# Finer-grained hand-off of the updated x between the two layers: column-block residual updates, rescaling and transposes at the layer boundary

A Trainium2 kernel in raw Bass, reviewed for correctness before it was run.

## The reference

~~~python
import math
import jax, jax.numpy as jnp
from jax import lax
import numpy as np
D_MODEL = 2048
BATCH = 1
SEQ = 256
DEPTH = 2
EXPAND = 2
W_MIX = EXPAND * D_MODEL
W_CONV = W_MIX // 2
CONV_GROUPS = 16
CONV_WIDTH = 3
N_RET_HEADS = 8
W_RET = W_MIX - W_CONV
RET_DV = W_RET // N_RET_HEADS
RET_DK = RET_DV // 2
W_QK = N_RET_HEADS * RET_DK
RET_CHUNK = 128
ROPE_THETA = 10000.0
NORM_EPS = 1e-6
W_IN_SPLITS = (W_CONV, W_CONV, W_CONV, W_CONV, W_QK, W_QK, W_RET, W_RET)
W_IN_TOTAL = sum(W_IN_SPLITS)
kernel_name = "hybrid_shortconv_retention_parallel_heads"
def _rmsnorm(x, gain):
    xf = x.astype(jnp.float32)
    y = xf * lax.rsqrt(jnp.mean(xf * xf, axis=-1, keepdims=True) + NORM_EPS)
    return (y * gain.astype(jnp.float32)).astype(x.dtype)
def _rope(t, positions):
    half = t.shape[-1] // 2
    inv_freq = ROPE_THETA ** (-jnp.arange(half, dtype=jnp.float32) / half)
    ang = positions.astype(jnp.float32)[..., None] * inv_freq
    cos, sin = jnp.cos(ang)[:, :, None, :], jnp.sin(ang)[:, :, None, :]
    tf = t.astype(jnp.float32)
    t1, t2 = tf[..., :half], tf[..., half:]
    return jnp.concatenate([t1 * cos - t2 * sin, t1 * sin + t2 * cos], axis=-1)
def _causal_short_conv(u, w):
    s = u.shape[1]
    up = jnp.pad(u, ((0, 0), (CONV_WIDTH - 1, 0), (0, 0)))
    return sum(w[k] * up[:, k:k + s] for k in range(CONV_WIDTH))
def _retention_chunkwise(q, k, v):
    b, s, h, dk = q.shape
    dv = v.shape[-1]
    n = s // RET_CHUNK
    log_gamma = jnp.log(1.0 - 2.0 ** (-5.0 - jnp.arange(h, dtype=jnp.float32)))
    idx = jnp.arange(RET_CHUNK, dtype=jnp.float32)
    diff = idx[:, None] - idx[None, :]
    decay_in = jnp.where(diff[None] >= 0,
                         jnp.exp(jnp.maximum(diff, 0.0)[None] * log_gamma[:, None, None]), 0.0)
    zeta = jnp.exp((RET_CHUNK - 1 - idx)[:, None] * log_gamma[None])
    xi = jnp.exp((idx + 1.0)[:, None] * log_gamma[None])
    gamma_chunk = jnp.exp(RET_CHUNK * log_gamma)
    qc = q.reshape(b, n, RET_CHUNK, h, dk)
    kc = k.reshape(b, n, RET_CHUNK, h, dk)
    vc = v.reshape(b, n, RET_CHUNK, h, dv)
    scores = jnp.einsum('bnihd,bnjhd->bnhij', qc, kc) * decay_in[None, None]
    inner = jnp.einsum('bnhij,bnjhe->bnihe', scores, vc)
    kv = jnp.einsum('bnjhd,bnjhe->bnhde', kc * zeta[None, None, :, :, None], vc)
    def step(state, kv_i):
        return gamma_chunk[None, :, None, None] * state + kv_i, state
    _, states_prev = lax.scan(step, jnp.zeros((b, h, dk, dv), jnp.float32), jnp.moveaxis(kv, 1, 0))
    states_prev = jnp.moveaxis(states_prev, 0, 1)
    cross = jnp.einsum('bnihd,bnhde->bnihe', qc, states_prev) * xi[None, None, :, :, None]
    return (inner + cross).reshape(b, s, h, dv)
def _head_groupnorm(y, gain):
    mu = jnp.mean(y, axis=-1, keepdims=True)
    var = jnp.mean(jnp.square(y - mu), axis=-1, keepdims=True)
    yn = (y - mu) * lax.rsqrt(var + NORM_EPS)
    return yn.reshape(y.shape[0], y.shape[1], -1) * gain.astype(jnp.float32)
def _mixer_layer(x, c, positions, norm_pre, norm_post, w_ada, b_ada, w_in, conv_w, gn_gain, w_out):
    b, s, _ = x.shape
    mod = jax.nn.silu(c) @ w_ada + b_ada
    shift, scale, gate = jnp.split(mod, 3, axis=-1)
    h = _rmsnorm(x, norm_pre) * (1.0 + scale[:, None, :]) + shift[:, None, :]
    z = h @ w_in
    offs = list(np.cumsum(W_IN_SPLITS)[:-1])
    gb, gcin, u, g_c, q, k, v, g_r = jnp.split(z, offs, axis=-1)
    y_conv = gb * _causal_short_conv(gcin * u, conv_w)
    y_conv = y_conv * jax.nn.silu(g_c)
    q = _rope(q.reshape(b, s, N_RET_HEADS, RET_DK), positions)
    k = _rope(k.reshape(b, s, N_RET_HEADS, RET_DK), positions) * (RET_DK ** -0.5)
    v = v.reshape(b, s, N_RET_HEADS, RET_DV).astype(jnp.float32)
    ret = _head_groupnorm(_retention_chunkwise(q, k, v), gn_gain).astype(x.dtype)
    y_ret = ret * jax.nn.silu(g_r)
    o = jnp.concatenate([y_conv, y_ret], axis=-1) @ w_out
    return x + gate[:, None, :] * _rmsnorm(o, norm_post)
def setup_inputs(seed: int = 0) -> dict:
    key = jax.random.key(seed)
    ks = jax.random.split(key, 12)
    f32 = jnp.float32
    x = jax.random.normal(ks[0], (BATCH, SEQ, D_MODEL), f32)
    c = jax.random.normal(ks[1], (BATCH, D_MODEL), f32)
    offset = jax.random.randint(ks[2], (BATCH, 1), 0, 1024, dtype=jnp.int32)
    positions = jnp.arange(SEQ, dtype=jnp.int32)[None, :] + offset
    norm_pre = 1.0 + 0.05 * jax.random.normal(ks[3], (DEPTH, D_MODEL), f32)
    norm_post = 1.0 + 0.05 * jax.random.normal(ks[4], (DEPTH, D_MODEL), f32)
    w_ada = 0.1 * D_MODEL ** -0.5 * jax.random.normal(ks[5], (DEPTH, D_MODEL, 3 * D_MODEL), f32)
    b_ada = 0.01 * jax.random.normal(ks[6], (DEPTH, 3 * D_MODEL), f32)
    w_in = D_MODEL ** -0.5 * jax.random.normal(ks[7], (DEPTH, D_MODEL, W_IN_TOTAL), f32)
    conv_w = CONV_WIDTH ** -0.5 * jax.random.normal(ks[8], (DEPTH, CONV_WIDTH, W_CONV), f32)
    gn_gain = 1.0 + 0.05 * jax.random.normal(ks[9], (DEPTH, W_RET), f32)
    w_out = W_MIX ** -0.5 * jax.random.normal(ks[10], (DEPTH, W_MIX, D_MODEL), f32)
    return {"x": x, "c": c, "positions": positions, "norm_pre": norm_pre, "norm_post": norm_post,
            "w_ada": w_ada, "b_ada": b_ada, "w_in": w_in, "conv_w": conv_w,
            "gn_gain": gn_gain, "w_out": w_out}
def reference(x, c, positions, norm_pre, norm_post, w_ada, b_ada, w_in, conv_w, gn_gain, w_out):
    for l in range(DEPTH):
        x = _mixer_layer(x, c, positions, norm_pre[l], norm_post[l], w_ada[l], b_ada[l],
                         w_in[l], conv_w[l], gn_gain[l], w_out[l])
    return x
_drawn_inputs = setup_inputs
def setup_inputs(seed=0):
    import zlib
    import numpy as np
    out = dict(_drawn_inputs(seed))
    spreads = {}
    factors = {'norm_pre': 6.423, 'norm_post': 8.0, 'b_ada': 3.971, 'gn_gain': 200.0}
    for name, (base, spread) in spreads.items():
        noise = np.random.default_rng([zlib.crc32(name.encode()), seed]).standard_normal(out[name].shape)
        drawn = base * np.exp(spread * noise) if base else spread * noise
        out[name] = __import__('jax').numpy.asarray(drawn.astype(out[name].dtype))
    for name, factor in factors.items():
        out[name] = (out[name] * factor).astype(out[name].dtype)
    return out
~~~

## The kernel before

This version passed the check below.

Parts that the change does not touch are left out, as marked.

~~~python
import math
from collections import namedtuple
from contextlib import ExitStack
from itertools import chain
import numpy as np
import concourse.bass as bass
from concourse import mybir
F32 = mybir.dt.float32
F32R = mybir.dt.float32r
I32 = mybir.dt.int32
ALU = mybir.AluOpType
ACT = mybir.ActivationFunctionType
P = 128
D = 2048
S = 256
LAYERS = 2
KT = D // P
NT = S // P
W_CONV = 2048
HEADS = 8
DK, DV = 128, 256
HALF = DK // 2
W_QK = HEADS * DK
CONV_K = 3
EPS = 1e-6
COL_GB, COL_GC, COL_U, COL_G = 0, W_CONV, 2 * W_CONV, 3 * W_CONV
COL_Q = 4 * W_CONV
COL_V = COL_Q + 2 * W_QK
COL_GR = COL_V + HEADS * DV
BLK = 512
TILES = BLK // P
CK = 4
GROUPS = KT // CK
TURNS = 4
NB = D // BLK
OUT_CH = 2 * D // (CK * P)
SLOTS = 4
RING = 4
COL = 32
SQUARE = 32
QK, VV, GR, GC, UU, GG, GB = range(7)
BLOCKS = 7
BLOCK_COL = {VV: COL_V, GR: COL_GR, GC: COL_GC, UU: COL_U, GG: COL_G, GB: COL_GB}
OUT_ORDER = (0, 1, 2, 4, 5, 6, 7, 3)
PRM_B, PRM_PRE, PRM_GN, PRM_C, PRM_CW = 0, 96, 128, 160, 176
PRM = 272
FRONT_GROUPS = ((0, 2), (2, 2), (4, 4), (8, 4), (12, 4))
LAST_GROUP = len(FRONT_GROUPS) - 1
EARLY, EARLY_AFTER = (QK, VV, GR), 1
Chunk = namedtuple("Chunk", "out l j b g q first last k0 halves")
# ... lines 51 to 72 left out
CH = chunk_table()
AT_IN = {(c.l, c.j, c.b, c.g): n for n, c in enumerate(CH) if not c.out}
AT_OUT = {(c.l, c.j, c.g): n for n, c in enumerate(CH) if c.out}
FRONT = len(FRONT_GROUPS) * BLOCKS + len(EARLY)
HALVES = [sum(c.halves for c in CH[:n]) for n in range(len(CH) + 1)]
SPILL = 2
PART_NO, FIN_NO = {}, {}
for c in CH[:FRONT]:
    if c.g == 0:
        PART_NO[c.j, c.b] = len(PART_NO) + 1
    else:
        FIN_NO[c.g, c.b] = len(FIN_NO) + 1
NEXT = AT_IN[1, 0, 0, 0]
BY_TILES = [(AT_OUT[l, NB - 1, OUT_CH - 2], AT_OUT[l, NB - 1, OUT_CH - 1]) for l in range(LAYERS)] + [(NEXT, NEXT + 1)]
IN_RING = [(n, h) for n, c in enumerate(CH) if n != NEXT for h in range(c.halves)]
RING_NO = {nh: u for u, nh in enumerate(IN_RING)}
UNITS = [(0, g, half, None) for g in range(GROUPS) for half in range(2)]
UNITS += [(1, g, half, i) for i in range(NT) for g in range(2) for half in range(2)]
UNITS += [(1, g, half, None) for g in range(2, GROUPS) for half in range(2)]
UNIT = {u: k for k, u in enumerate(UNITS)}
COLUMNS = [(0, g, None) for g in range(len(FRONT_GROUPS))]
COLUMNS += [(1, g, i) for i in range(NT) for g in range(2)] + [(1, g, None) for g in (2, 3)]
COLUMN = {u: k for k, u in enumerate(COLUMNS)}
FRONT_CHUNKS = [(2 * g + part, kc) for g, (_, tiles) in enumerate(FRONT_GROUPS) for part in range(2)
                for kc in range(tiles)]
FRONT_FIRST = 2 * FRONT_GROUPS[0][1]
FRONT_BLOCKS = 2 * len(FRONT_GROUPS)
FRONT_VECTOR = {k: () for k in range(6)}
FRONT_VECTOR.update({6: (1, 3), 7: (1,), 8: (1, 3), 9: (1,)})
FRONT_LOAD = {2: 2, 4: 2, 7: 2, 9: 2, 11: 2, 14: 2, 16: 2, 18: 2, 21: 2, 22: 2, 24: 2, 25: 2, 28: 2, 29: 2}
FRONT_USE = {1: ((2, 0), (2, 1)), 3: ((3, 0), (3, 1)), 7: ((4, 0), (4, 1)), 9: ((4, 2), (4, 3)),
# ... lines 104 to 108 left out
FRONT_ROW = {2: 2, 4: 3, 10: 4, 15: 5, 20: 6, 21: 7, 27: 8, 28: 9}
FRONT_SUM = {2: 2, 4: 3, 10: 4, 21: 7, 28: 9}
FRONT_SUM_AMID = {15: 5, 21: 6, 28: 8}
FRONT_MOD = {3: (2,), 5: (3,), 11: (4,), 16: (5,), 22: (6, 7), 29: (8, 9)}
FRONT_H = {6: 1, 23: 3, 30: 4}
FRONT_H_AMID = {17: 2}
Steps_at = namedtuple("Steps_at", "rope radd trq qkt v scores p inner stats sgr yn mult tr yrhi yrlo"
                      " gcopy cu back tap sg gate ymul trg yhi ylo")
USUAL = Steps_at(rope=5, radd=6, trq=6, qkt=8, v=9, scores=7, p=9, inner=9, stats=11, sgr=13, yn=13, mult=14,
                 tr=14, yrhi=16, yrlo=17, gcopy=17, cu=21, back=22, tap=(22, 24, 25), sg=25, gate=29,
                 ymul=30, trg=30, yhi=32, ylo=33)
FIRST = Steps_at(rope=2, radd=3, trq=4, qkt=6, v=3, scores=6, p=8, inner=9, stats=11, sgr=7, yn=13, mult=13,
                 tr=17, yrhi=19, yrlo=20, gcopy=99, cu=8, back=9, tap=(11, 14, 15), sg=9, gate=10,
                 ymul=17, trg=21, yhi=23, ylo=24)
SECOND = USUAL._replace(gcopy=14, cu=18, back=19, tap=(19, 21, 22), sg=22, gate=26, ymul=27, trg=27, yhi=29, ylo=30)
ALL_TURNS = LAYERS * TURNS
MOST = 112
# ... lines 126 to 129 left out
ADA = [(part, g) for g in range(GROUPS) for part in (1, 0)]
ADA_CHUNKS = [[base(t) + s for s in at] for t, at in (
    (1, (11, 12, 15, 16)), (1, (20, 22, 23, 24)), (2, (3, 4, 7, 8)), (2, (12, 15, 16, 17)),
    (2, (20, 21, 23, 26)), (3, (1, 3, 4, 7)), (3, (10, 12, 13, 15)), (3, (18, 20, 21, 23)))]
ADA_SUM = [base(t) + s for t, s in ((1, 18), (1, 24), (2, 10), (2, 18), (2, 27), (3, 8), (3, 16), (3, 24))]
GATE_CHUNKS, GATE_SUM, GATE_AT = (0, 2, 4, 5), 6, 7
# ... lines 136 to 156 left out
LOADS = load_table()
RINGS = {True: [what for what in LOADS if what[0] == "front"], False: [what for what in LOADS if what[0] != "front"]}
PLACE = {what: i for ring in RINGS.values() for i, what in enumerate(ring)}
# ... lines 160 to 167 left out
STAGED = stage_values()
def build(nc, x, c, positions, norm_pre, norm_post, w_ada, b_ada, w_in, conv_w, gn_gain, w_out,
          consts, decay, out):
    ctx = ExitStack()
    with ctx:
        top = [-(-nc.sbuf_base // 64) * 64]
        def place(name, shape, dt=F32, at=None):
            offset = top[0] if at is None else at
            t = nc.alloc_sbuf_tensor_at(name, shape, dt, offset=offset)
# ... lines 177 to 184 left out
        def sem(name):
            return ctx.enter_context(nc.semaphore(name))
# ... lines 187 to 239 left out
        c_cols, _ = place("c_cols", [P, KT, COL], F32, at_r4)
        def wide(t):
            return t[:, :, :].rearrange("p a s -> p (a s)")
        def tok(t):
            return wide(t).rearrange("p (i n) -> p i n", i=NT)
        def psum(name):
            return ctx.enter_context(nc.psum_tensor(name, [P, NT, BLK], F32))
        Z = [psum("Z0"), psum("Z1")]
        A, B = psum("A"), psum("B")
# ... lines 249 to 399 left out
        def w_free(n, h):
# ... lines 401 to 405 left out
            return HALVES[m] + k + 1
        def unit_tiles(half):
            return range(4) if half is None else range(2 * half, 2 * half + 2)
        def tokens(i):
# ... lines 410 to 419 left out
        def _(sp):
            def rows_of(w, kc):
                return w[kc * CK * P:(kc + 1) * CK * P, :].rearrange("(a p) n -> p a n", p=P)
            for i in range(NT):
                sp.dma_start(xt[:, i, :], x[0, i * P:(i + 1) * P, :]).then_inc(s_x, 16)
            for what in LOADS:
                kind, n, kc = what
                ring, i = RINGS[kind == "front"], PLACE[what]
                slot = i % SLOTS
                if i >= SLOTS:
                    was, m, k = ring[i - SLOTS]
                    if was == "w":
                        sp.wait_ge(s_lo, HALVES[m + 1])
                    elif was == "front":
                        sp.wait_ge(s_fv if on_vector(m, k) else s_front, front_done(m, k))
                    else:
                        before = sum(a in ("ada", "gate") for a, _, _ in ring[:i - SLOTS])
                        sp.wait_ge(s_adac, before + 1)
                dst = stage[:, slot, :, :]
                if kind == "front":
                    k0, tiles = FRONT_GROUPS[n // 2]
                    at, rows_ = front_rows_of(n, kc)
                    col = (1 - n % 2) * D + k0 * P
                    src = w_ada[0, at * P:(at + rows_) * P, col:col + tiles * P].rearrange("(a p) n -> p a n", p=P)
                    sp.dma_start(front_tile(n, kc)[0], src).then_inc(s_fstage[slot], 16)
                elif kind == "ada":
                    part_, g = ADA[n]
                    col = part_ * D + g * BLK
                    sp.dma_start(dst, rows_of(w_ada[1, :, :], kc)[:, :, col:col + BLK]).then_inc(s_stage[slot], 16)
                elif kind == "gate":
                    col = 2 * D + (n % NB) * BLK
                    sp.dma_start(dst, rows_of(w_ada[n // NB, :, :], kc)[:, :, col:col + BLK])\
                        .then_inc(s_stage[slot], 16)
                else:
                    ch = CH[n]
                    if ch.out:
                        src = rows_of(w_out[ch.l, :, :], OUT_ORDER[ch.g])[:, :, ch.j * BLK:(ch.j + 1) * BLK]
                        sp.dma_start(dst, src).then_inc(s_stage[slot], 16)
                    else:
                        tiles = 2 * ch.halves
                        src = w_in[ch.l, ch.k0 * P:(ch.k0 + tiles) * P, :].rearrange("(a p) n -> p a n", p=P)
                        if ch.b == QK:
                            for part_ in range(2):
                                col = COL_Q + part_ * W_QK + ch.j * 2 * DK
                                sp.dma_start(dst[:, 0:tiles, part_ * 2 * DK:(part_ + 1) * 2 * DK],
                                             src[:, :, col:col + 2 * DK]).then_inc(s_stage[slot], 16)
                        else:
                            col = BLOCK_COL[ch.b] + ch.j * BLK
                            sp.dma_start(dst[:, 0:tiles, :], src[:, :, col:col + BLK]).then_inc(s_stage[slot], 16)
                    if n == 4:
                        sp.dma_start(dec[:, :, :], decay[0, :, :, :]).then_inc(s_dec, 16)
                    for t in turn_of(n):
                        if n - base(t) == steps(t).p + 6 and t < ALL_TURNS - 1:
                            sp.wait_ge(s_p, t + 1)
                            sp.dma_start(dec[:, :, :], decay[(t + 1) % TURNS, :, :, :]).then_inc(s_dec, 16)
            for i in range(NT):
                for piece in range(2):
                    sp.wait_ge(s_xn, 4 + 2 * i + piece + 1)
                    cols = slice(piece * D // 2, (piece + 1) * D // 2)
                    sp.dma_start(out[0, i * P:(i + 1) * P, cols], xt[:, i, cols]).then_inc(s_out, 16)
            sp.wait_ge(s_out, 16 * 2 * NT)
        @block.scalar
        def _(act):
            N = nc.scalar
            def cast(n, h):
                if h == 0:
                    act.wait_ge(s_stage[slot_of(n)], STAGED["w", n, 0])
                if w_free(n, h):
                    act.wait_ge(s_pe, w_free(n, h))
                N.copy(w_bufs(n, h)[0], stage[:, slot_of(n), 2 * h:2 * h + 2, :]).then_inc(s_hi, 1)
            def h_unit(l, g, half, i):
                group = g if l else max(m for m, (k0, _) in enumerate(FRONT_GROUPS) if k0 <= 4 * g + 2 * half)
                act.wait_ge(s_ga, len(FRONT_GROUPS) * l + group + 1)
                act.wait_ge(s_xt, COLUMN[l, group, i] + 1)
                if GROUPS * l + g >= 2:
                    before = GROUPS * l + g - 2
                    act.wait_ge(s_h, group_units(before // GROUPS, before % GROUPS))
                for t in unit_tiles(half):
                    k = 4 * g + t
                    src = xt_bank(l, g)[:, :, t * P:(t + 1) * P]
                    dst = tmp_buf(g)[:, t, :].rearrange("p (i n) -> p i n", i=NT)
                    if i is not None:
                        src, dst = src[:, i, :], dst[:, i, :]
                    ins = N.activation(dst, src, ACT.Identity, bias=mod[:, l, k:k + 1], scale=ga[:, l, k:k + 1])
                ins.then_inc(s_tmp, 1)
                if l == 0:
                    act.wait_ge(s_tmp, UNIT[l, g, half, i] + 1)
                    k = unit_tiles(half)
                    N.copy(H[:, CK * g + k.start:CK * g + k.stop, 0:S], tmp_buf(g)[:, k.start:k.stop, :])\
                        .then_inc(s_hhi, 1)
            def h_full(l, k0, tiles):
                for k in range(k0, k0 + tiles, 2):
                    h_unit(l, k // 4, k % 4 // 2, None)
            def x_scaled(g):
                if g == 0:
                    act.wait_ge(s_pow, 1)
                else:
                    act.wait_ge(s_xt, COLUMN[0, g - 1, None] + 1)
                k0, tiles = FRONT_GROUPS[g]
                for i in range(NT):
                    ins = N.activation(v_sb[:, i, 0:P * tiles], xt[:, i, P * k0:P * (k0 + tiles)], ACT.Copy,
                                       scale=rs2[:, NT + i:NT + i + 1])
                ins.then_inc(s_xs, 1)
            def x_scaled_late(dst, tiles, cols):
                act.wait_ge(s_pow, 5)
                act.wait_ge(s_xn, 2 if cols.start == 0 else 2 * NT)
                act.wait_ge(s_cv, TURNS)
                for k, i in enumerate(tiles):
                    n = cols.stop - cols.start
                    ins = N.activation(wide(dst)[:, k * n:(k + 1) * n], xt[:, i, cols], ACT.Copy,
                                       scale=rs2[:, NT + i:NT + i + 1])
                ins.then_inc(s_xs, 1)
            def square(l, nb, i):
                if i == 0:
                    act.wait_ge(s_o0, NB * l + nb + 1)
                else:
                    act.wait_ge(s_pe, HALVES[AT_OUT[l, nb, OUT_CH - 1] + 1])
                if l + nb:
                    act.wait_ge(s_sq, 2 * (NB * l + nb - 1) + i + 1)
# ... lines 539 to 544 left out
            def og_square(nb, i):
                act.wait_ge(s_og, og_no(0, nb, i))
                if nb + i:
                    act.wait_ge(s_ogsq, NT * nb + i)
                N.activation(wide(R4)[:, 0:BLK], og[:, i, nb * BLK:(nb + 1) * BLK], ACT.Square,
                             accum_out=ogsq[:, i, nb:nb + 1]).then_inc(s_ogsq, 1)
            act.dma_start(ident[:, :], consts).then_inc(s_par, 16)
# ... lines 552 to 565 left out
            for i in range(NT):
                N.activation(part[:, 2 * i:2 * i + 2, :, :].rearrange("p a b c -> p (a b c)"), xt[:, i, :], ACT.Square,
                             accum_out=xsq[:, i:i + 1]).then_inc(s_xsq, 1)
            act.wait_ge(s_prm, 2)
# ... lines 570 to 575 left out
            for n, ch in enumerate(CH):
# ... lines 577 to 584 left out
                    h_full(0, *FRONT_GROUPS[FRONT_H_AMID[n]])
                if n < FRONT and ch.j == 0 and ch.b == 0 and ch.g < LAST_GROUP:
                    x_scaled(ch.g + 1)
                if n == AT_IN[0, 0, 0, 2]:
                    act.wait_ge(s_ang, 1)
                    N.activation(sin_t[:, :, :], wide(R2)[:, 0:NT * HALF], ACT.Sin).then_inc(s_sin, 1)
                    N.activation(cos_t[:, :, :], wide(R2)[:, 0:NT * HALF], ACT.Sin, scale=0.5).then_inc(s_sin, 1)
                if n == NEXT + 1:
                    square(0, NB - 1, 1)
                    h_unit(1, 0, 0, 0)
                    og_square(NB - 1, 1)
                    h_unit(1, 0, 1, 0)
                if ch.halves > 1:
                    cast(n, 1)
                if ch.out and ch.j == 0 and ch.g == 2:
                    act.wait_ge(s_pe, HALVES[AT_OUT[ch.l, 0, 0]])
                    gate_bias = b_ada[ch.l, 2 * D:3 * D]
                    act.dma_start(rows[:, 0, :], gate_bias.partition_broadcast(P)).then_inc(s_rows, 16)
                    act.dma_start(rows[:, 1, :], norm_post[ch.l, :].partition_broadcast(P)).then_inc(s_rows, 16)
                if n == NEXT:
                    square(0, NB - 1, 0)
                    og_square(NB - 1, 0)
                if n == NEXT + 1:
                    for half in range(2):
                        h_unit(1, 1, half, 0)
                    x_scaled_late(v_sb, (1,), slice(0, 2 * BLK))
                    for g in range(2):
                        for half in range(2):
                            h_unit(1, g, half, 1)
                    x_scaled_late(R4, range(NT), slice(2 * BLK, 3 * BLK))
                    act.wait_ge(s_xt, COLUMN[1, 1, 1] + 1)
                    x_scaled_late(v_sb, range(NT), slice(3 * BLK, 4 * BLK))
                if n in FRONT_H:
                    h_full(0, *FRONT_GROUPS[FRONT_H[n]])
                if ch.l == 1 and not ch.out and ch.j == 0 and ch.b == QK and ch.g > 1:
                    h_full(1, CK * ch.g, CK)
                if ch.out and ch.g == 1 and ch.j > 0:
# ... lines 622 to 625 left out
                for t in turn_of(n):
# ... lines 627 to 634 left out
                    if s == at.v and t > 0:
                        act.wait_ge(*z_done(t, VV))
                        act.wait_ge(s_in, t)
                        if t == TURNS:
                            act.wait_ge(s_cv, t)
                        N.copy(v_sb[:, :, :], z_of(t, VV)).then_inc(taken(t, VV)[0], 1)
                    if s == at.sgr:
                        if t == 0:
# ... lines 643 to 655 left out
                    if s == (at.yn if t else 2):
                        if t == 0:
                            act.wait_ge(s_ga, len(FRONT_GROUPS))
                        else:
                            act.wait_ge(s_cv, t)
                        j = t % TURNS
                        for k in range(CONV_K):
                            row = conv_w[t // TURNS, k, j * BLK:(j + 1) * BLK]
                            dst = taps[j][:, k, :] if j < TURNS - 1 else v_sb[:, k, :] if k < 2 else acc2[:, :]
                            act.dma_start(dst, row.partition_broadcast(P)).then_inc(s_taps, 16)
                    if s == at.yrhi:
                        act.wait_ge(s_tr, t + 1)
# ... lines 668 to 698 left out
        def _(dve):
            V = nc.vector
# ... lines 701 to 706 left out
            def ada_chunk(what, kc, count):
                i = PLACE[what]
                dve.wait_ge(s_stage[i % SLOTS], STAGED[what])
                if kc == 0:
                    m, g = count // GROUPS, 0
                    dve.wait_ge(s_sum, FRONT_BLOCKS + min(m, len(ADA)))
                    if m > len(ADA):
                        dve.wait_ge(s_g16, m - len(ADA))
                else:
                    dve.wait_ge(s_adac, count)
# ... lines 717 to 738 left out
            def gains(l, k0, tiles, count):
                dve.wait_ge(s_mod, count)
                V.scalar_tensor_tensor(ga[:, l, k0:k0 + tiles], mod[:, l, KT + k0:KT + k0 + tiles], 1.0,
                                       prm[:, PRM_PRE + KT * l + k0:PRM_PRE + KT * l + k0 + tiles],
                                       ALU.add, ALU.mult).then_inc(s_ga, 1)
            def h_split(l, g, half, i=None):
                k, lo = unit_tiles(half), tokens(i)
                tmp = tmp_buf(g)[:, k.start:k.stop, lo]
# ... lines 747 to 753 left out
            def variance(src, col):
# ... lines 755 to 757 left out
                V.tensor_scalar(var, var, 1.0 / D, EPS, ALU.mult, ALU.add).then_inc(s_var, 1)
            def diagonal():
                V.tensor_scalar(diag[:, :], ident[:, 0:P], rs2[:, NT:NT + 1], None, ALU.mult)\
                    .then_inc(s_diag, 1)
# ... lines 762 to 768 left out
            def cross(nb, i):
# ... lines 770 to 773 left out
                elif nb:
                    dve.wait_ge(*z_free(CH[AT_OUT[0, nb - 1, 0]].q))
                V.tensor_tensor_reduce(wide(R4)[:, BLK:2 * BLK], og[:, i, cols], xt[:, i, cols], 2.0, 0.0,
                                       ALU.mult, ALU.add, xog[:, i, nb:nb + 1])\
                    .then_inc(*((s_cross, 1) if i == 0 else (z_free(CH[AT_OUT[0, nb, 0]].q)[0], 1)))
            def x_variance(i):
# ... lines 780 to 786 left out
                me.then(V.tensor_reduce(sums[1], ogsq[:, i, :], mybir.AxisListType.X, ALU.add))
                dve.wait_ge(s_pow, 2 + 2 * i)
                me.wait()
                me.then(V.tensor_scalar(sums[1], sums[1], rs2[:, i:i + 1], sums[0], ALU.mult, ALU.add))
# ... lines 791 to 794 left out
            def gate_squares(m):
                dve.wait_ge(s_adac, GROUPS * (len(ADA) + m + 1))
                me.then(V.transpose(acc2[:, :], acc[:, :]))
                if m:
# ... lines 799 to 802 left out
            def gate_row(l, nb):
                dve.wait_ge(s_rows, 32 * (l + 1))
                dve.wait_ge(s_gsum, NB * l + nb + 1)
                cols = slice(nb * BLK, (nb + 1) * BLK)
                sums = B[:, 0, 0:BLK // SQUARE].rearrange("p (c o) -> p c o", o=1).broadcast_to([P, BLK // SQUARE, SQUARE])
                me.then(V.transpose(acc2[:, :].rearrange("p (c b) -> p c b", b=SQUARE), sums))
                me.wait()
                me.then(V.tensor_tensor(wide(R2)[:, 0:BLK], acc2[:, :], rows[:, 0, cols], ALU.add))
                me.wait()
                V.tensor_tensor(wide(R2)[:, 0:BLK], wide(R2)[:, 0:BLK], rows[:, 1, cols], ALU.mult)\
                    .then_inc(s_gp, 1)
            def o_end(l, i):
                dve.wait_ge(s_sq, 2 * (NB * l + NB - 1) + i + 1)
                variance(ssq[:, i, :], i)
                gated(l, NB - 1, i)
            def x_new(l, i, piece):
                if piece == 0:
                    dve.wait_ge(s_pow, 2 + 2 * i if l == 0 else 6 + i)
                    if i == 0 or l == 0:
                        dve.wait_ge(s_og, og_no(l, NB - 1, i))
                    else:
                        dve.wait_ge(*z_free(CH[AT_OUT[l, NB - 1, 0]].q))
                cols = slice(piece * D // 2, (piece + 1) * D // 2)
                V.scalar_tensor_tensor(xt[:, i, cols], og[:, i, cols], rs2[:, i:i + 1], xt[:, i, cols],
                                       ALU.mult, ALU.add).then_inc(s_xn, 1)
            def conv_tap(t, n_back):
                row, b = tap_row(t, CONV_K - 1 - n_back), behind_buf(t)
                if n_back == 0:
                    dve.wait_ge(s_taps, 16 * CONV_K * (t + 1))
                    dve.wait_ge(s_in, t + 1)
                    if t:
                        dve.wait_ge(s_trg, t)
                    dve.wait_ge(*taken(t, UU))
# ... lines 836 to 846 left out
            def front_rows(k, kc):
# ... lines 848 to 854 left out
                for a in range(rows_):
                    c_a = c_silu[:, at + a:at + a + 1]
                    if (kc, a) == (first, 0):
                        ins = V.tensor_scalar(sums, tile[:, a, :], c_a, None, ALU.mult)
                    else:
                        me.wait()
# ... lines 861 to 864 left out
            def front_row(k):
                cols = slice(0, P * FRONT_GROUPS[k // 2][1])
                dve.wait_ge(s_front, front_done(k, front_last(k)))
                if not FRONT_VECTOR[k]:
                    if k > 1:
                        dve.wait_ge(s_sum, k - 1)
                    V.tensor_copy(front_acc(k)[:, cols], A[:, k % 2, cols]).then_inc(s_row, 1)
                else:
                    V.tensor_tensor(front_acc(k)[:, cols], A[:, k % 2, cols], front_acc(k)[:, cols], ALU.add)\
                        .then_inc(s_row, 1)
            def front_mods(k):
# ... lines 876 to 878 left out
            def front_split(g):
                k0, tiles = FRONT_GROUPS[g]
                for k in range(k0, k0 + tiles, 2):
                    h_split(0, k // 4, k % 4 // 2)
            V.memset(c_cols[:, :, :], 0.0).then_inc(s_zeros, 1)
            for i, (col, n) in enumerate(((PRM_PRE, 80), (PRM_B, 96), (PRM_CW, 96))):
# ... lines 885 to 897 left out
            V.tensor_scalar(var2[:, NT:2 * NT], xsq[:, :], 1.0 / D, EPS, ALU.mult, ALU.add).then_inc(s_var, 1)
            me.then(V.tensor_scalar(x_floor[:, :], xsq[:, :], D * EPS, None, ALU.add))
            front_row(0)
            front_mods(0)
            front_row(1)
            front_mods(1)
            low(0, 0)
            h_split(0, 0, 0)
            ada_seen = 0
            for n, ch in enumerate(CH):
                if n == NEXT + 1:
                    dve.wait_ge(s_pow, 3)
                    diagonal()
                if n:
                    low(n, 0)
                if 0 <= n - SPILL < FRONT and CH[n - SPILL].g > 0:
                    was = CH[n - SPILL]
                    dve.wait_ge(s_pe, HALVES[n - SPILL + 1])
                    if was.g == 1:
                        dve.wait_ge(s_part, PART_NO[0, was.b])
                    else:
                        dve.wait_ge(s_fin, FIN_NO[was.g - 1, was.b])
                    dst = v_sb[:, :, :] if (was.g, was.b) == (LAST_GROUP, VV) else part[:, was.b, :, :]
                    V.tensor_tensor(dst, Z[was.q % 2][:, :, :], part[:, was.b, :, :], ALU.add).then_inc(s_fin, 1)
                for b in EARLY:
                    last = AT_IN[0, 1, b, GROUPS - 1]
                    if n == last + SPILL:
                        dve.wait_ge(s_pe, HALVES[last + 1])
                        dve.wait_ge(s_part, PART_NO[1, b])
                        V.tensor_tensor(z_of(1, b), Z[block_no(1, b) % 2][:, :, :], z_of(1, b), ALU.add)\
                            .then_inc(z_free(block_no(1, b))[0], 1)
                if n in FRONT_H_AMID:
                    front_split(FRONT_H_AMID[n])
                if n == NEXT + 1:
                    o_end(0, 1)
                    cross(NB - 1, 1)
                    h_split(1, 0, 0, 0)
                    x_variance(1)
                    h_split(1, 0, 1, 0)
                    x_new(0, 1, 0)
                if ch.halves > 1:
                    low(n, 1)
                if n == NEXT:
                    o_end(0, 0)
                    cross(NB - 1, 0)
                    x_variance(0)
                    x_new(0, 0, 0)
                if n == NEXT + 1:
                    for half in range(2):
                        h_split(1, 1, half, 0)
                    x_new(0, 0, 1)
                    x_new(0, 1, 1)
                    for g in range(2):
                        for half in range(2):
                            h_split(1, g, half, 1)
                if n in FRONT_MOD:
                    for k in FRONT_MOD[n]:
                        dve.wait_ge(s_mod, k)
                        front_mods(k)
                if n in FRONT_ROW:
                    front_row(FRONT_ROW[n])
                if n in FRONT_H:
                    front_split(FRONT_H[n])
                for k, kc in FRONT_USE.get(n, ()):
                    if on_vector(k, kc):
                        front_rows(k, kc)
                if ch.l == 1 and not ch.out and ch.j == 0 and ch.b == QK and ch.g > 1:
                    for half in range(2):
                        h_split(1, ch.g, half)
                for m, at_n in enumerate(ADA_SUM):
                    if n in ADA_CHUNKS[m]:
# ... lines 969 to 1073 left out
        def _(pool):
            G = nc.gpsimd
            me = Chain(pool, s_pd)
            def step(ins):
                me.then(ins)
                me.wait()
            def rstd(k, cols):
                pool.wait_ge(s_var, k)
                G.tensor_tensor(rs2[:, cols], var2[:, cols], mhalf[:, cols], ALU.pow).then_inc(s_pow, 1)
            step(G.memset(mhalf[:, :], -0.5))
            rstd(1, slice(NT, 2 * NT))
# ... lines 1085 to 1112 left out
            def zeros(t):
# ... lines 1114 to 1118 left out
                ins.then_inc(s_zero, 1)
            pool.wait_ge(s_ga, len(FRONT_GROUPS))
            zeros(0)
            for t in range(ALL_TURNS):
# ... lines 1123 to 1133 left out
                if t == TURNS - 1:
                    for i in range(NT):
                        rstd(2 + 2 * i, slice(i, i + 1))
                        rstd(3 + 2 * i, slice(NT + i, NT + i + 1))
            for i in range(NT):
                rstd(6 + i, slice(i, i + 1))
        @block.tensor
        def _(pe):
            T = nc.tensor
            I = ident[:, 0:P]
            def z_wait(n):
                ch = CH[n]
                if not ch.first or ch.q < 2:
                    return
                was = CH[ch.q - 2]
# ... lines 1149 to 1169 left out
                    ins = T.matmul(z[:, i, :], hl, wh, start=False, stop=stop)
                if i == 0 and ch.out and ch.last and h == 1:
                    ins.then_inc(s_o0, 1)
                if i == NT - 1:
                    ins.then_inc(s_pe, 1)
            def by_tiles(pair):
                z_wait(pair[0])
                for i in range(NT):
                    for n in pair:
                        if n == NEXT + 1 and i == 0:
                            pe.wait_ge(s_xs, len(FRONT_GROUPS) + 1)
                            for g in range(2):
                                x_late(g, (1,), wide(v_sb)[:, g * BLK:(g + 1) * BLK])
                        if n == NEXT + 1 and i == 1:
                            pe.wait_ge(s_tmp, group_units(1, 0))
                            pe.wait_ge(s_xs, len(FRONT_GROUPS) + 2)
                            x_late(2, range(NT), wide(R4))
                        for h in range(2):
                            if n >= NEXT and not CH[n].out:
                                pe.wait_ge(s_h, UNIT[1, n - NEXT, h, i] + 1)
                            if i == 0:
                                pe.wait_ge(s_lo, HALVES[n] + h + 1)
                            products(n, h, i)
            def front_chunk(k, kc):
                tile, sem_, value = front_tile(k, kc)
                at, rows_ = front_rows_of(k, kc)
                pe.wait_ge(sem_, value)
                if kc == 0 and k >= 2:
                    pe.wait_ge(s_mod, k - 1)
                for a in range(rows_):
                    col = COL * (a % CK)
                    ins = T.matmul(A[col:col + COL, k % 2, 0:P * FRONT_GROUPS[k // 2][1]], c_cols[:, at + a, :],
                                   tile[:, a, :], start=kc == 0 and a < CK,
                                   stop=kc == front_last(k) and a >= rows_ - CK)
                ins.then_inc(s_front, 1)
            def bridge(dst, times):
                for _ in range(times):
                    T.matmul(dst[:, 0:2 * P], I, prm[:, 0:2 * P], start=True, stop=True)
            def over_partitions(bank, src=acc, tiles=TILES):
                for t in range(tiles):
# ... lines 1210 to 1214 left out
            def front_columns(g):
                pe.wait_ge(s_xs, g + 1)
                k0, tiles = FRONT_GROUPS[g]
                for i in range(NT):
                    for k in range(k0, k0 + tiles):
                        t = k % 4
                        ins = T.transpose(xt_bank(0, g)[:, i, t * P:(t + 1) * P], v_sb[:, i, (k - k0) * P:(k - k0 + 1) * P], I)
                ins.then_inc(s_xt, 1)
            def x_columns(g):
                for t in range(TILES):
                    k = CK * g + t
                    ins = T.matmul(xt_bank(1, g)[:, 0, t * P:(t + 1) * P], xt[:, 0, k * P:(k + 1) * P], diag[:, :],
                                   start=True, stop=True)
                ins.then_inc(s_xt, 1)
            def x_late(g, tiles, src):
                for n, i in enumerate(tiles):
                    for t in range(TILES):
                        ins = T.transpose(xt_bank(1, g)[:, i, t * P:(t + 1) * P],
                                          src[:, n * BLK + t * P:n * BLK + (t + 1) * P], I)
                ins.then_inc(s_xt, 1)
            def turned(dst, src):
                for e in range(4):
                    for i in range(NT):
                        ins = T.transpose(dst[:, e, i * P:(i + 1) * P], src[:, i, e * P:(e + 1) * P], I)
                return ins
            pe.wait_ge(s_par, 16 * 10)
# ... lines 1241 to 1247 left out
                    front_sum(k)
                    if k == 0:
                        front_columns(0)
            bridge(Z[0][:, 0, :], 8)
            for n, ch in enumerate(CH):
                if n == NEXT:
                    z_wait(n)
                    pe.wait_ge(s_diag, 1)
                    for g in range(2):
                        x_columns(g)
                for pair in BY_TILES:
                    if n == pair[1]:
                        by_tiles(pair)
                if n not in chain(*BY_TILES):
                    z_wait(n)
                    for h in range(ch.halves):
                        if not ch.out and ch.b == QK and ch.j == 0:
                            k = ch.k0 + 2 * h
                            pe.wait_ge(s_h, UNIT[ch.l, k // 4, k % 4 // 2, None] + 1)
                        if ch.out and ch.j == 0 and h == 0:
                            g = OUT_ORDER[ch.g]
# ... lines 1269 to 1274 left out
                for k, kc in FRONT_USE.get(n, ()):
                    if not on_vector(k, kc):
                        front_chunk(k, kc)
                if n < FRONT and ch.j == 0 and ch.g < LAST_GROUP:
                    if ch.b == 1:
                        pe.wait_ge(s_tmp, FRONT_GROUPS[ch.g + 1][0] // 2)
                        front_columns(ch.g + 1)
                if n in FRONT_SUM:
                    front_sum(FRONT_SUM[n])
                if n == NEXT + 1:
                    pe.wait_ge(s_tmp, group_units(1, 1))
                    pe.wait_ge(s_xs, len(FRONT_GROUPS) + 3)
                    x_late(3, range(NT), wide(v_sb))
                for m, at_n in enumerate(ADA_SUM):
                    if n == at_n:
                        pe.wait_ge(s_adac, GROUPS * (m + 1))
                        pe.wait_ge(s_mod, FRONT_BLOCKS + m)
                        t, s = max((t, n - base(t)) for t in turn_of(n))
                        if s < USUAL.scores:
                            pe.wait_ge(s_ylo, t)
                        elif s < USUAL.tr:
# ... lines 1296 to 1365 left out
_INS = ["x", "c", "positions", "norm_pre", "norm_post", "w_ada", "b_ada", "w_in", "conv_w", "gn_gain", "w_out"]
def kernel(**inputs):
# ... lines 1368 to 1371 left out
    for name in _INS:
        a = np.ascontiguousarray(inputs[name])
        arrays[f"in_{name}"] = a
        args.append(nc.dram_tensor(f"in_{name}", a.shape, mybir.dt.from_np(a.dtype), kind="ExternalInput").ap())
    for name, a in zip(("consts", "decay"), constants()):
        arrays[name] = a
        args.append(nc.dram_tensor(name, a.shape, F32, kind="ExternalInput").ap())
    args.append(nc.dram_tensor("out", (1, S, D), F32, kind="ExternalOutput").ap())
# ... lines 1380 to 1383 left out
~~~

## The change

At the boundary between the layers, the residual update of `xt` is cut from 1024-column pieces into 512-column blocks, so that scaling and transposing the new x can start sooner. A table `X_NEW` gives the `s_xn` count at which each block is ready. The diagonal used for token tile 0 is built one chunk earlier, and the `h_split` calls move ahead of the work for token tile 1. On the tensor engine, the transposes for tile 1 now sit between the products of chunk `NEXT + 1`, so it has matmuls to run while it waits for them.

~~~diff
--- before.py
+++ after.py
@@ -37,8 +37,9 @@
 SLOTS = 4
 RING = 4
 COL = 32
 SQUARE = 32
+X_NEW = (3, 4, 6, 8)
 QK, VV, GR, GC, UU, GG, GB = range(7)
 BLOCKS = 7
 BLOCK_COL = {VV: COL_V, GR: COL_GR, GC: COL_GC, UU: COL_U, GG: COL_G, GB: COL_GB}
 OUT_ORDER = (0, 1, 2, 4, 5, 6, 7, 3)
@@ -473,9 +474,9 @@
                             sp.wait_ge(s_p, t + 1)
                             sp.dma_start(dec[:, :, :], decay[(t + 1) % TURNS, :, :, :]).then_inc(s_dec, 16)
             for i in range(NT):
                 for piece in range(2):
-                    sp.wait_ge(s_xn, 4 + 2 * i + piece + 1)
+                    sp.wait_ge(s_xn, X_NEW[-1] + 2 * i + piece + 1)
                     cols = slice(piece * D // 2, (piece + 1) * D // 2)
                     sp.dma_start(out[0, i * P:(i + 1) * P, cols], xt[:, i, cols]).then_inc(s_out, 16)
             sp.wait_ge(s_out, 16 * 2 * NT)
         @block.scalar
@@ -519,15 +520,15 @@
                 for i in range(NT):
                     ins = N.activation(v_sb[:, i, 0:P * tiles], xt[:, i, P * k0:P * (k0 + tiles)], ACT.Copy,
                                        scale=rs2[:, NT + i:NT + i + 1])
                 ins.then_inc(s_xs, 1)
-            def x_scaled_late(dst, tiles, cols):
+            def x_scaled_late(dst, tiles, cols, at=0):
                 act.wait_ge(s_pow, 5)
-                act.wait_ge(s_xn, 2 if cols.start == 0 else 2 * NT)
+                act.wait_ge(s_xn, X_NEW[cols.start // BLK])
                 act.wait_ge(s_cv, TURNS)
                 for k, i in enumerate(tiles):
                     n = cols.stop - cols.start
-                    ins = N.activation(wide(dst)[:, k * n:(k + 1) * n], xt[:, i, cols], ACT.Copy,
+                    ins = N.activation(wide(dst)[:, at + k * n:at + (k + 1) * n], xt[:, i, cols], ACT.Copy,
                                        scale=rs2[:, NT + i:NT + i + 1])
                 ins.then_inc(s_xs, 1)
             def square(l, nb, i):
                 if i == 0:
@@ -590,11 +591,11 @@
                     N.activation(sin_t[:, :, :], wide(R2)[:, 0:NT * HALF], ACT.Sin).then_inc(s_sin, 1)
                     N.activation(cos_t[:, :, :], wide(R2)[:, 0:NT * HALF], ACT.Sin, scale=0.5).then_inc(s_sin, 1)
                 if n == NEXT + 1:
                     square(0, NB - 1, 1)
-                    h_unit(1, 0, 0, 0)
+                    for half in range(2):
+                        h_unit(1, 0, half, 0)
                     og_square(NB - 1, 1)
-                    h_unit(1, 0, 1, 0)
                 if ch.halves > 1:
                     cast(n, 1)
                 if ch.out and ch.j == 0 and ch.g == 2:
                     act.wait_ge(s_pe, HALVES[AT_OUT[ch.l, 0, 0]])
@@ -606,10 +607,10 @@
                     og_square(NB - 1, 0)
                 if n == NEXT + 1:
                     for half in range(2):
                         h_unit(1, 1, half, 0)
-                    x_scaled_late(v_sb, (1,), slice(0, 2 * BLK))
                     for g in range(2):
+                        x_scaled_late(v_sb, (1,), slice(g * BLK, (g + 1) * BLK), g * BLK)
                         for half in range(2):
                             h_unit(1, g, half, 1)
                     x_scaled_late(R4, range(NT), slice(2 * BLK, 3 * BLK))
                     act.wait_ge(s_xt, COLUMN[1, 1, 1] + 1)
@@ -814,16 +815,18 @@
             def o_end(l, i):
                 dve.wait_ge(s_sq, 2 * (NB * l + NB - 1) + i + 1)
                 variance(ssq[:, i, :], i)
                 gated(l, NB - 1, i)
-            def x_new(l, i, piece):
+            def x_new(l, i, piece, half=None):
                 if piece == 0:
                     dve.wait_ge(s_pow, 2 + 2 * i if l == 0 else 6 + i)
                     if i == 0 or l == 0:
                         dve.wait_ge(s_og, og_no(l, NB - 1, i))
                     else:
                         dve.wait_ge(*z_free(CH[AT_OUT[l, NB - 1, 0]].q))
                 cols = slice(piece * D // 2, (piece + 1) * D // 2)
+                if half is not None:
+                    cols = slice(cols.start + half * BLK, cols.start + (half + 1) * BLK)
                 V.scalar_tensor_tensor(xt[:, i, cols], og[:, i, cols], rs2[:, i:i + 1], xt[:, i, cols],
                                        ALU.mult, ALU.add).then_inc(s_xn, 1)
             def conv_tap(t, n_back):
                 row, b = tap_row(t, CONV_K - 1 - n_back), behind_buf(t)
@@ -904,11 +907,8 @@
             low(0, 0)
             h_split(0, 0, 0)
             ada_seen = 0
             for n, ch in enumerate(CH):
-                if n == NEXT + 1:
-                    dve.wait_ge(s_pow, 3)
-                    diagonal()
                 if n:
                     low(n, 0)
                 if 0 <= n - SPILL < FRONT and CH[n - SPILL].g > 0:
                     was = CH[n - SPILL]
@@ -929,28 +929,32 @@
                 if n in FRONT_H_AMID:
                     front_split(FRONT_H_AMID[n])
                 if n == NEXT + 1:
                     o_end(0, 1)
+                    h_split(1, 0, 0, 0)
                     cross(NB - 1, 1)
-                    h_split(1, 0, 0, 0)
+                    h_split(1, 0, 1, 0)
                     x_variance(1)
-                    h_split(1, 0, 1, 0)
-                    x_new(0, 1, 0)
+                    h_split(1, 1, 0, 0)
+                    x_new(0, 1, 0, 0)
                 if ch.halves > 1:
                     low(n, 1)
                 if n == NEXT:
                     o_end(0, 0)
                     cross(NB - 1, 0)
                     x_variance(0)
-                    x_new(0, 0, 0)
+                    x_new(0, 0, 0, 0)
+                    dve.wait_ge(s_pow, 3)
+                    diagonal()
+                    x_new(0, 0, 0, 1)
                 if n == NEXT + 1:
-                    for half in range(2):
-                        h_split(1, 1, half, 0)
-                    x_new(0, 0, 1)
-                    x_new(0, 1, 1)
+                    h_split(1, 1, 1, 0)
+                    x_new(0, 1, 0, 1)
                     for g in range(2):
                         for half in range(2):
                             h_split(1, g, half, 1)
+                        for i in range(NT):
+                            x_new(0, i, 1, g)
                 if n in FRONT_MOD:
                     for k in FRONT_MOD[n]:
                         dve.wait_ge(s_mod, k)
                         front_mods(k)
@@ -1175,22 +1179,21 @@
             def by_tiles(pair):
                 z_wait(pair[0])
                 for i in range(NT):
                     for n in pair:
-                        if n == NEXT + 1 and i == 0:
-                            pe.wait_ge(s_xs, len(FRONT_GROUPS) + 1)
-                            for g in range(2):
-                                x_late(g, (1,), wide(v_sb)[:, g * BLK:(g + 1) * BLK])
                         if n == NEXT + 1 and i == 1:
                             pe.wait_ge(s_tmp, group_units(1, 0))
-                            pe.wait_ge(s_xs, len(FRONT_GROUPS) + 2)
+                            pe.wait_ge(s_xs, len(FRONT_GROUPS) + 3)
                             x_late(2, range(NT), wide(R4))
                         for h in range(2):
                             if n >= NEXT and not CH[n].out:
                                 pe.wait_ge(s_h, UNIT[1, n - NEXT, h, i] + 1)
                             if i == 0:
                                 pe.wait_ge(s_lo, HALVES[n] + h + 1)
                             products(n, h, i)
+                            if n == NEXT + 1 and i == 0:
+                                pe.wait_ge(s_xs, len(FRONT_GROUPS) + 1 + h)
+                                x_late(h, (1,), wide(v_sb)[:, h * BLK:(h + 1) * BLK])
             def front_chunk(k, kc):
                 tile, sem_, value = front_tile(k, kc)
                 at, rows_ = front_rows_of(k, kc)
                 pe.wait_ge(sem_, value)
@@ -1253,8 +1256,9 @@
                 if n == NEXT:
                     z_wait(n)
                     pe.wait_ge(s_diag, 1)
                     for g in range(2):
+                        pe.wait_ge(s_xn, g + 1)
                         x_columns(g)
                 for pair in BY_TILES:
                     if n == pair[1]:
                         by_tiles(pair)
@@ -1282,9 +1286,9 @@
                 if n in FRONT_SUM:
                     front_sum(FRONT_SUM[n])
                 if n == NEXT + 1:
                     pe.wait_ge(s_tmp, group_units(1, 1))
-                    pe.wait_ge(s_xs, len(FRONT_GROUPS) + 3)
+                    pe.wait_ge(s_xs, len(FRONT_GROUPS) + 4)
                     x_late(3, range(NT), wide(v_sb))
                 for m, at_n in enumerate(ADA_SUM):
                     if n == at_n:
                         pe.wait_ge(s_adac, GROUPS * (m + 1))
~~~

## The check

The check is the build for the chip, then a run in the instruction-level simulator with its race detector on. The run must end, and the outputs must be finite and agree with the reference within bounds. The ways it can end:

A. it passes
B. a data race: two accesses to the same memory (SBUF, PSUM or DRAM) that nothing orders, a PSUM bank conflict among them
C. a semaphore race: a wait that different increments can meet, or an increment or clear that is not ordered with a wait and can change what the wait sees
D. deadlock or hang: instructions wait on each other for ever, whether the build finds the cycle, the simulator stops, or the run times out
E. NaN or inf turns up in an output or on the way
F. wrong values: finite, but they differ from the reference by more than the check allows
G. a read of memory that was never written or still holds another tile's data, or an access out of bounds
H. the build refuses the kernel: no space, an operand or instruction that the hardware rules do not allow, or a check of the builder such as low-precision accumulation
I. the chip stops the program with an error

## The review, before the run

The change moves work on three engines and renumbers `s_xn` and `s_xs`. The main risks are a stale count, a cycle of waits, and a lost implicit ordering.

**Counts of `s_xn`.** Only the vector engine increments it.
- At `NEXT`, `x_new(0,0,0,0)` gives 1 and `x_new(0,0,0,1)` gives 2.
- At `NEXT + 1`, `x_new(0,1,0,0)` gives 3 and `x_new(0,1,0,1)` gives 4. The `g` loop then gives 5 and 6 (columns 1024–1535, both token tiles), and 7 and 8 (columns 1536–2047).
- `X_NEW = (3, 4, 6, 8)`, indexed by `cols.start // BLK`, names the last write each `x_scaled_late` needs. The first two calls read only tile 1; the last two read both tiles.
- `pe.wait_ge(s_xn, g + 1)` covers columns 0–511, then 512–1023, of tile 0, which is what `x_columns(g)` reads.
- The last layer still uses whole pieces, giving 9 to 12. The output DMA waits for `X_NEW[-1] + 2 * i + piece + 1`, also 9 to 12.

**Counts of `s_xs`.** The front gives 5. The late scalings give 6 and 7 (`v_sb` halves), 8 (`R4`) and 9 (`v_sb` again). The tensor engine waits for 6 and 7 through `len(FRONT_GROUPS) + 1 + h`, then 8 and 9. All match.

**Unit order.** `UNITS` wants (0,0),(0,1),(1,0),(1,1) of tile 0, then the same for tile 1. The new `h_unit` and `h_split` orders both follow this. `s_xt` keeps `COLUMNS` order: two `x_columns`, then `x_late` 0, 1, 2, 3.

**Deadlock.**
- The vector engine now runs `h_split(1, 1, 0, 0)` before `low(n, 1)`. It needs `h_unit(1,1,0,0)`, which follows `cast(n, 1)` on the scalar engine. That cast needs only staged data and a ring buffer of an earlier chunk, not `low(n, 1)`.
- `x_variance(1)` needs `og_square(NB - 1, 1)`, now behind `h_unit(1,0,1,0)`. That unit needs `x_columns(0)`, which needs `s_diag` and `s_xn` 1, both produced at `NEXT`.
- `diagonal()` waits for `s_pow` 3, which needs `s_var` 3 from the preceding `x_variance(0)`. Pool runs `rstd(3)` directly after `rstd(2)`.
- `x_late(0)` follows the first half's products and needs `s_xs` 6, hence `s_xn` 3. The second half needs `low(n, 1)`, with no dependence on `x_late(0)`. `x_late(1)` needs `s_xs` 7, behind `h_unit(1,0,*,1)`, which needs only `x_late(0)`. The chain is acyclic.

**Buffers.**
- The two `v_sb` writes land at `at` = 0 and 512, the slices `x_late` reads. The third `v_sb` write still waits for `s_xt` at `COLUMN[1, 1, 1] + 1`.
- The write to `R4` waits for `s_xn` 6, after `cross(NB - 1, 1)`. Its `s_pow` 5 wait follows `x_variance(1)`, which consumes the last `ogsq`.
- Concurrent accesses to `xt` are in disjoint 512-column blocks.
- Reads of `rs2` keep their `s_pow` guards; piece 1 follows piece 0's waits on the same queue.

**PSUM.** Token tiles occupy different banks of `xt_bank`. `x_late(2)` keeps its `s_tmp` guard for the banks of group 0. Transposes already sat inside the open Z accumulation; only their position among the products moves. Per the Trainium skill's page "PSUM — Partial Sum Buffer", a start flag clears bits only in its own bank and quadrants, so Z's partial sums survive.

**Least trusted place.** `s_diag` now arrives during `NEXT`, so `x_columns` may overlap the rest of that vector-engine iteration. A read of A or B there would have lost its ordering. Visible step tables put no turn work at step 0 of a usual turn, and `gate_row` must precede `o_end(0, 0)`, hence also `s_diag`. A wait on `s_xn` in omitted code would also be stale, but every visible consumer was updated.

**Numerics.** The arithmetic per element is unchanged.

Chances: A 90%, B 4%, C 1%, D 2%, E 0.5%, F 1.5%, G 0.5%, H 0.4%, I 0.1%.

Forecast: A

## The result

The version passed the check. It also gave the right result on a Trainium2 chip.

## Which parts matter

Each of these was run through the same check:

- the change without its part at lines 944 to 1185 (from `x_new(0, 0, 0)`) of the kernel before: deadlocked ("DeadlockException: Deadlock detected! / simulate(): machine quiescent with 10 timeline(s) still parked — deadlock: /   core 0 I-10274: parked on SemWait { wait: SyncWait { sync_type: semaphore, id: 136, ant_name: Some("rstd_on_diagonals"), wait_mode: sem_ge_imm, wait_value: Some(1), wait_reg: None }, receive_overhead_ns: 12 }")
- the change without its part at lines 1193 to 1286 (from `def front_chunk(k, kc):`) of the kernel before: failed with a data race ("RaceCondition: Single-core race (core 0) / READ(xt_52) without proper synchronization with prior op WRITE(xt_52) which is DVE instruction #783, but this READ is only synchronized with DVE instructions through #782. / Prior Instruction I-4634 : DVE TensorScalarPtr wait:S[o_gated]>=7 out=[dt.float32@xt_52_set+512:[[4096, 128], [1, 512]]] in=[dt.float32@og_91_set+512:[[4096, 128], [1, 512]], dt.float32@rs2_86_set:[[4, 128], [1, 1]], dt.float32@xt_52_set+512:[[4096, 128], [1, 512]]] op0=AluOpType.mult reverse0=False op1=AluOpType.add reverse1=False apply_tra")

## Why

The change replaces one ordering by two narrower ones. Both part-runs fail where that replacement is incomplete.

**Tile 0 of `xt` against `x_columns`.** Before the change, `diagonal()` stood at the top of the vector engine's trip `NEXT + 1`. The whole `x_new(0, 0, 0)` had run in trip `NEXT`, so `pe.wait_ge(s_diag, 1)` also covered columns 0–1023 of token tile 0.

Now `diagonal()` stands between `x_new(0, 0, 0, 0)` and `x_new(0, 0, 0, 1)`. `s_diag` therefore no longer covers columns 512–1023. The new `pe.wait_ge(s_xn, g + 1)` does: for `g` = 1 it needs count 2, which the second half-write gives.

The run without lines 1193 to 1286 lacks that wait, and with it the interleaved `x_late` calls and the raised last `s_xs` wait. It reports a race on `xt_52`. The write is `xt_52_set+512:[[4096, 128], [1, 512]]`, with `rs2` at offset 0. Row length 4096 is two token tiles of 2048, so this is tile 0, columns 512–1023: the call `x_new(0, 0, 0, 1)`. It is vector instruction #783, and the read is ordered only through #782. In code order #782 would be `diagonal()`, and the matching reader is `x_columns(1)`; the printed message names neither, so both are inferred. By the same ordering the wait for count 1 at `g` = 0 looks redundant (not run).

**The move of `diagonal()`.** The waiter is `pe.wait_ge(s_diag, 1)` in the tensor engine's trip `NEXT`, ahead of `x_columns`. The holder was first in the vector engine's trip `NEXT + 1` and is now inside its trip `NEXT`.

The run without lines 944 to 1185 keeps the deletion at the top of the loop but lacks the added call, so no visible line calls `diagonal()`. The wait for value 1 on `rstd_on_diagonals` never ends. That this name is `s_diag` is inferred, since the declaration is left out. This run also leaves `s_xn`, the order of `h_split` and the `x_late` calls in a mixed state, so it tests the two ends of the move and not the remaining lines.

The new place is reachable because `dve.wait_ge(s_pow, 3)` follows `x_variance(0)`. Placed before that call, it would presumably wait for a power that its own later work feeds (not run).

**Counts.** `x_new` gives 1 and 2 at `NEXT`, then 3, 4, 5, 6, 7, 8 at `NEXT + 1`. `X_NEW = (3, 4, 6, 8)` names the last write that each late scaling reads. The output DMA starts from `X_NEW[-1]`, so it waits for 9 to 12. One scaling became two, so the later `s_xs` waits rise to `len(FRONT_GROUPS) + 3` and `len(FRONT_GROUPS) + 4`. Leaving either at its old value would let a transpose start before its scaling had finished (not run separately).

**The interleaved transposes.** `x_late(h, ...)` follows `products(n, h, i)` at `i` = 0. `x_late(1)` needs the second scaling. On the scalar engine that scaling follows the `h_unit` calls for group 0 of tile 1, which of the tile 1 transposes need only `x_late(0)`. The waits close no cycle, and the full version ran to its end.

The runs do not isolate the `at` offsets, the earlier `h_split` calls or the position of `x_late`. Those rest on reading and on the pass of the whole.

## On a chip

This version did give the right result on a Trainium2 chip, so what stays open is timing that neither that run nor the simulator met. The skill page "PSUM — Partial Sum Buffer" says two engines in one bank and quadrant at once raise `PSUM_COLLISION` and can return wrong data; the race detector's pass is the evidence shown that these accesses are ordered.

## The review in hindsight

The forecast was right. The deciding step was the count of `s_xn` together with "`pe.wait_ge(s_xn, g + 1)` covers columns 0–511, then 512–1023, of tile 0, which is what `x_columns(g)` reads". The run without that wait, which lacked other lines too, failed on exactly the second of those blocks. The deadlock trace bears on half of the other pillar, `s_xn` 1 and `s_diag` "both produced at `NEXT`": the printed wait is, by inference, on `s_diag`, and it says nothing of `s_xn`.

There is one real flaw. The review saw that `s_diag` "now arrives during `NEXT`", but under its least trusted place, of the orderings that `s_diag` had carried, it asked only about reads of A or B. It did not say that `s_diag` had also been ordering the second half of `x_new(0, 0, 0)`, which is why the new wait is needed and not merely extra. Setting `diagonal()` beside the two half-writes in vector order shows this without a run. "Concurrent accesses to `xt` are in disjoint 512-column blocks" states the outcome without naming the waits that make it so.

## What to carry to other kernels

When a signal moves earlier on its engine, list every write and read it used to follow, not only the one it is named for; each one it has now passed that a waiter relied on needs some other ordering, as `x_new(0, 0, 0, 1)` needed `pe.wait_ge(s_xn, g + 1)` here. When a signal's call is deleted in one place and added in another, check both ends against the waiter, because with only the deletion, and nothing else raising the semaphore, the wait never ends.
